# A change to a kernel

A Trainium2 kernel in Tile. Each change is traced through the code before it is run; then its result is given, and at the end why.

## The inputs

From the reference program:

~~~python
D_MODEL = 1024
BATCH = 1
SEQ = 2048
DEPTH = 1
DEC_BATCH = 8
DEC_SEQ = 16
PAST_LEN = 512
CHUNK = 64
Q_BLOCK = 128
EPS = 1e-6
D_SSD = 512
SSD_HEAD_DIM = 64
N_SSD_HEADS = D_SSD // SSD_HEAD_DIM
N_SSD_GROUPS = 2
SSD_HEADS_PER_GROUP = N_SSD_HEADS // N_SSD_GROUPS
D_STATE = 128
SSD_CONV_W = 4
SSD_CONV_DIM = D_SSD + 2 * N_SSD_GROUPS * D_STATE
D_FOX = 512
FOX_HEAD_DIM = 64
N_FOX_HEADS = D_FOX // FOX_HEAD_DIM
FOX_SCALE = FOX_HEAD_DIM ** -0.5
D_MIX = D_SSD + D_FOX
IN_COLS = D_SSD + SSD_CONV_DIM + N_SSD_HEADS + 3 * D_FOX + N_FOX_HEADS
D_FF = 2816
FFN_CONV_W = 3
kernel_name = 'hymba_ssd_fox_convffn_stream_step'
_drawn_inputs = setup_inputs
def setup_inputs(seed: int = 0) -> dict:
    key = jax.random.key(seed)
    ks = jax.random.split(key, 24)
    f32 = jnp.float32
    nrm = lambda k, shape, s=1.0: jax.random.normal(k, shape, f32) * s
    dt0 = jnp.exp(jax.random.uniform(ks[12], (DEPTH, N_SSD_HEADS), f32) * (math.log(0.1) - math.log(0.001)) + math.log(0.001))
    return {
        'x_prompt': nrm(ks[0], (BATCH, SEQ, D_MODEL)),
        'x_sample': nrm(ks[1], (DEC_BATCH, DEC_SEQ, D_MODEL)),
        'cache_fox_k': nrm(ks[2], (DEPTH, DEC_BATCH, PAST_LEN, N_FOX_HEADS, FOX_HEAD_DIM)),
        'cache_fox_v': nrm(ks[3], (DEPTH, DEC_BATCH, PAST_LEN, N_FOX_HEADS, FOX_HEAD_DIM)),
        'cache_fox_logf': jax.nn.log_sigmoid(nrm(ks[4], (DEPTH, DEC_BATCH, PAST_LEN, N_FOX_HEADS)) + 3.0),
        'state_ssd': nrm(ks[5], (DEPTH, DEC_BATCH, N_SSD_HEADS, SSD_HEAD_DIM, D_STATE), 0.5),
        'state_ssd_conv': nrm(ks[6], (DEPTH, DEC_BATCH, SSD_CONV_W - 1, SSD_CONV_DIM)),
        'state_ffn_conv': nrm(ks[7], (DEPTH, DEC_BATCH, FFN_CONV_W - 1, 2 * D_FF)),
        'norm1_g': 1.0 + nrm(ks[8], (DEPTH, D_MODEL), 0.02),
        'w_in': nrm(ks[9], (DEPTH, D_MODEL, IN_COLS), D_MODEL ** -0.5),
        'ssd_conv_w': nrm(ks[10], (DEPTH, SSD_CONV_W, SSD_CONV_DIM), SSD_CONV_W ** -0.5),
        'ssd_conv_b': nrm(ks[11], (DEPTH, SSD_CONV_DIM), 0.02),
        'ssd_dt_bias': dt0 + jnp.log(-jnp.expm1(-dt0)),
        'ssd_a_log': jnp.log(jax.random.uniform(ks[13], (DEPTH, N_SSD_HEADS), f32, 1.0, 16.0)),
        'ssd_d': 1.0 + nrm(ks[14], (DEPTH, N_SSD_HEADS), 0.1),
        'ssd_norm_g': 1.0 + nrm(ks[15], (DEPTH, D_SSD), 0.02),
        'fox_f_bias': jax.random.uniform(ks[16], (DEPTH, N_FOX_HEADS), f32, 1.0, 5.0),
        'w_out': nrm(ks[17], (DEPTH, D_MIX, D_MODEL), D_MIX ** -0.5),
        'norm2_g': 1.0 + nrm(ks[18], (DEPTH, D_MODEL), 0.02),
        'w_up': nrm(ks[19], (DEPTH, D_MODEL, 2 * D_FF), D_MODEL ** -0.5),
        'ffn_conv_w': nrm(ks[20], (DEPTH, FFN_CONV_W, 2 * D_FF), FFN_CONV_W ** -0.5),
        'ffn_conv_b': nrm(ks[21], (DEPTH, 2 * D_FF), 0.02),
        'w_down': nrm(ks[22], (DEPTH, D_FF, D_MODEL), D_FF ** -0.5),
        'final_norm_g': 1.0 + nrm(ks[23], (D_MODEL,), 0.02),
    }
def setup_inputs(seed=0):
    import zlib
    import numpy as np
    out = dict(_drawn_inputs(seed))
    spreads = {}
    factors = {'cache_fox_logf': 8.203,
     'ssd_norm_g': 3.718,
     'norm2_g': 2.874,
     'ffn_conv_b': 4.457,
     'final_norm_g': 8.437}
    for name, (base, spread) in spreads.items():
        noise = np.random.default_rng([zlib.crc32(name.encode()), seed]).standard_normal(out[name].shape)
        drawn = base * np.exp(spread * noise) if base else spread * noise
        out[name] = __import__('jax').numpy.asarray(drawn.astype(out[name].dtype))
    for name, factor in factors.items():
        out[name] = (out[name] * factor).astype(out[name].dtype)
    return out
~~~

## The kernel

This version passes the check below. Parts that the changes do not touch are left out, as marked.

~~~python
from contextlib import ExitStack
import concourse.bass as bass
import concourse.tile as tile
from concourse import mybir
from concourse.masks import make_identity
from concourse._compat import with_exitstack
F32 = mybir.dt.float32
F32R = mybir.dt.float32r
BF16 = mybir.dt.bfloat16
AF = mybir.ActivationFunctionType
ALU = mybir.AluOpType
AX = mybir.AxisListType
PSUM = bass.MemoryType.PSUM
DRAM = bass.MemoryType.DRAM
P = 128
D = 1024
KT = D // P
SEQ = 2048
NB = 8
NT = 16
PAST = 512
TOK = SEQ + NB * NT
NTILE = TOK // P
SMP = NTILE - 1
H = 8
HD = 64
FF = 2816
NFF = FF // P
EPS = 1e-6
NEG = -1.0e30
C_Z, C_X, C_DT, C_Q, C_K, C_V, C_F = 0, 512, 1536, 1544, 2056, 2568, 3080
PAD1 = 4
PAD2 = 2
NPART = 4
FPARTS = [
    [(0, 384, False), (384, 768, False)],
    [(768, 1152, False), (1152, 1536, False)],
    [(1536, 1920, False), (1920, 2048, True)],
]
GRP = 2
KB = 4
DQ = "sass"
YB = 9
WB = 6
XB = 1
QB = 4
PB = 5
WA = 3
LEAD = 4
def win_width(w, pad):
    return pad + (w[1] - w[0]) + (P if w[2] else 0)
def win_tiles(w):
    return [c for c in range(w[0] // P, w[1] // P)] + ([SMP] if w[2] else [])
@with_exitstack
def hybrid_step(ctx: ExitStack, tc: tile.TileContext, i: dict, o: dict):
    nc = tc.nc
    V, S, G, T = nc.vector, nc.scalar, nc.gpsimd, nc.tensor
    dma, dW, dS, dA = ({"s": nc.sync, "a": nc.scalar, "g": nc.gpsimd}[x].dma_start for x in DQ)
    ctx.enter_context(nc.allow_non_contiguous_dma(reason="small layout moves"))
    dram = ctx.enter_context(tc.tile_pool(name="dram", bufs=1, space=DRAM))
    q1_d = dram.tile([H, 2, HD, SEQ], F32, name="q1_d")
    q2_d = dram.tile([H, 68, SEQ], F32, name="q2_d")
    k1_d = dram.tile([H, 2, HD, SEQ], F32, name="k1_d")
    k2_d = dram.tile([H, 68, SEQ], F32, name="k2_d")
    qs_d = dram.tile([4, P, P], F32, name="qs_d")
    z_d = dram.tile([NTILE, P, 512], F32, name="z_d")
    xb_d = dram.tile([NTILE, P, 8, P], F32, name="xb_d")
    mix_d = dram.tile([NTILE, P, KT, P], F32, name="mix_d")
    h_d = dram.tile([NTILE, P, D], F32, name="h_d")
    ac_d = dram.tile([NTILE, H, P], F32, name="ac_d")
    sf_d = dram.tile([2, NB, H, PAST], F32, name="sf_d")
    kT_d = o["p_fox_kT"]
    const = ctx.enter_context(tc.tile_pool(name="const", bufs=1))
    ident = const.tile([P, P], F32, name="ident")
    make_identity(nc, ident)
    mhalf = const.tile([P, 4], F32, name="mhalf")
    V.memset(mhalf, -0.5)
    B = ExitStack()
    cb = B.enter_context(tc.tile_pool(name="cb", bufs=1, side="right"))
    ones = cb.tile([P, P], F32, name="ones")
    V.memset(ones, 1.0)
    g1c = cb.tile([P, KT], F32, name="g1c")
    nc.scalar.dma_start(g1c, i["g1c"])
    def split(src, hi, lo, heng, leng):
        if heng is S:
            S.copy(hi, src)
        else:
            heng.tensor_copy(hi, src)
        leng.tensor_sub(lo, src, hi.bitcast(F32))
    def split2(src, hi, lo, leng):
        S.copy(hi, src)
        m = src.shape[1] // 2
        for c in (slice(0, m), slice(m, 2 * m)):
            leng.tensor_sub(lo[:, c], src[:, c], hi[:, c].bitcast(F32))
    def rsq(ss, n):
        G.tensor_scalar(ss, ss, 1.0 / n, EPS, op0=ALU.mult, op1=ALU.add)
        G.tensor_tensor(ss, ss, mhalf[:, 0:ss.shape[1]], op=ALU.pow)
    def mm3(ps, whi, wlo, wt, W, n):
        for k in range(n):
            T.matmul(ps[:, :W], whi(k), wt[:, 0, k, :W], start=k == 0, stop=False)
            T.matmul(ps[:, :W], whi(k), wt[:, 1, k, :W], start=False, stop=False)
            T.matmul(ps[:, :W], wlo(k), wt[:, 0, k, :W], start=False, stop=k == n - 1)
    def h3(ap):
        return ap.rearrange("p (h d) -> p h d", h=8)
    def b8(ap):
        return ap.unsqueeze(2).to_broadcast([P, 8, 64])
    A = ExitStack()
    bp = B.enter_context(tc.tile_pool(name="b", bufs=1, side="right"))
    psb = B.enter_context(tc.tile_pool(name="psb", bufs=1, space=PSUM, side="right"))
    ap_ = A.enter_context(tc.tile_pool(name="a", bufs=1, reuse_waits="tile"))
    psa = A.enter_context(tc.tile_pool(name="psa", bufs=1, space=PSUM, reuse_waits="tile"))
    def at(shape, tag, bufs, dt=F32):
        return ap_.tile(shape, dt, tag=tag, name=tag, bufs=bufs)
    def mmt():
        return psa.tile([P, 512], F32, tag="mm", name="mm", bufs=3)
    def tpt():
        return psa.tile([P, 512], F32, tag="mm", name="tp", bufs=3)
    def bt_(shape, tag, bufs, dt=F32):
        return bp.tile(shape, dt, tag=tag, name=tag, bufs=bufs)
    def pss():
        return psb.tile([P, 512], F32, tag="s", name="s", bufs=4)
    wins_of = {}
    def part_windows(p):
        t0 = p * 512
        return [(t0, t0 + 256, False), (t0 + 256, t0 + 512, p == 0)]
    def a_head(p):
        first = p == 0
        prev = wins_of[p - 1][-1] if p else None
        wins_of[p] = []
        todo = []
        for e, w in enumerate(part_windows(p)):
            todo.append((e, w, w[0] // P, 2, PAD1, i["xTw"][w[0] // 256]))
            if w[2]:
                todo.append((e, w, SMP, 1, PAD1 + w[1] - w[0], i["xTs"]))
        def load(e, w, c0, n, col, xsrc):
            xTs = []
            for kk in range(0, KT, 4):
                xT = at([P, 4, 256], "qk" if first and e and n == 2 else "xT", 2)
                dma(xT[:, :, :n * P], xsrc[:, kk:kk + 4])
                xTs.append(xT)
            return xTs
        def sizes_by_columns(n, xTs):
            sq = at([P, 2, 4, 256], "cmw", WA)
            for kk in range(2):
                S.activation(sq[:, kk, :, :n * P], xTs[kk][:, :, :n * P], AF.Square)
            pz = tpt()
            for c in range(n):
                for k in range(KT):
                    T.matmul(pz[:, c:c + 1], sq[:, k // 4, k % 4, c * P:(c + 1) * P], ones[:, 0:1], start=k == 0, stop=k == KT - 1)
            ss = at([P, 2], "ss", 4)
            V.tensor_scalar(ss[:, 0:n], pz[:, 0:n], 1.0 / D, EPS, op0=ALU.mult, op1=ALU.add)
            G.tensor_tensor(ss[:, 0:n], ss[:, 0:n], mhalf[:, 0:n], op=ALU.pow)
            return [ss[:, c:c + 1] for c in range(n)]
        def sizes(c):
            ss = at([P, 2], "ss", 4)
            for hf in range(2):
                xt = at([P, 512], "xt", XB)
                dA(xt, i["xr"][c][:, hf * 512:(hf + 1) * 512])
                S.activation(xt, xt, AF.Square, accum_out=ss[:, hf:hf + 1])
            V.tensor_add(ss[:, 0:1], ss[:, 0:1], ss[:, 1:2])
            rsq(ss[:, 0:1], D)
            return ss[:, 0:1]
        def diagonals(ss):
            dgs = []
            for x in ss:
                dg = at([P, P], "dg", 2)
                S.activation(dg, ident, AF.Identity, scale=x)
                dgs.append(dg)
            return dgs
        def rows(e, w, c0, n, col, xsrc, xTs, dgs):
            N = n * P
            if col == PAD1:
                W = win_width(w, PAD1)
                wt = at([P, 2, KT, W], f"nT{e}", 1, F32R)
                if not e and first:
                    V.memset(wt[:, :, :, 0:PAD1].bitcast(F32), 0.0)
                else:
                    pw, pt = wins_of[p][0] if e else prev
                    ed = PAD1 + pw[1] - pw[0]
                    V.tensor_copy(wt[:, :, :, 0:PAD1], pt[:, :, :, ed - PAD1:ed].bitcast(F32))
                wins_of[p].append((w, wt))
            wt = wins_of[p][e][1]
            pr = tpt()
            for c in range(n):
                T.matmul(pr[:, c * P:(c + 1) * P], ones, dgs[c], start=True, stop=True)
            for kk in range(0, KT, 4):
                xT = xTs[kk // 4]
                for k in range(4):
                    V.scalar_tensor_tensor(xT[:, k, :N], xT[:, k, :N], g1c[:, kk + k:kk + k + 1], pr[:, :N],
                                           op0=ALU.mult, op1=ALU.mult)
                split(xT[:, :, :N], wt[:, 0, kk:kk + 4, col:col + N], wt[:, 1, kk:kk + 4, col:col + N], S,
                      V if kk else G)
                if not kk:
                    yield
        if first:
            for t in todo:
                xTs = load(*t)
                dgs = diagonals(sizes_by_columns(t[3], xTs))
                yield
                for _ in rows(*t, xTs, dgs):
                    pass
                yield
            return
        xTs = load(*todo[0])
        ss = [sizes(todo[0][2] + c) for c in range(4)]
        yield
        dgs = diagonals(ss[0:2])
        yield
        yield from rows(*todo[0], xTs, dgs)
        xTs = load(*todo[1])
        dgs = diagonals(ss[2:4])
        yield
        yield from rows(*todo[1], xTs, dgs)
        yield
    def gates(p, dtf):
        n = 5 if p == 0 else 4
        cs = [SMP] if p == 0 else []
        t = at([P, 5, 16], "g_t", 1)
        u = at([P, 5, 16], "g_u", 1)
        s = at([P, 5, 16], "g_s", 1)
# ... lines 221 to 227 left out
        V.tensor_scalar_add(s, u, 2.0)
        V.reciprocal(s, s)
        V.tensor_mul(s, s, u)
        V.tensor_mul(z, s, s)
        V.tensor_scalar_mul(ac, z, 1.0 / 17)
        for m in (15, 13, 11, 9, 7, 5, 3):
            V.scalar_tensor_tensor(ac, ac, 1.0 / m, z, op0=ALU.add, op1=ALU.mult)
        V.scalar_tensor_tensor(ac, ac, 1.0, s, op0=ALU.add, op1=ALU.mult)
        V.tensor_scalar_max(t, t, 0.0)
        V.scalar_tensor_tensor(t, ac, 2.0, t, op0=ALU.mult, op1=ALU.add)
        ld = at([P, 5, 16], "g_ld", 1)[:, :n]
        V.tensor_mul(ld[:, :, 0:8], t[:, :, 0:8], abc[:, None, :].to_broadcast([P, n, 8]))
# ... lines 240 to 246 left out
        pc = tpt()
        T.matmul(pc[:, 0:64], tri, ld[:, 0:4].rearrange("p c x -> p (c x)"), start=True, stop=True)
        T.matmul(pc[:, 128:192], ones, ld[:, 0:4].rearrange("p c x -> p (c x)"), start=True, stop=True)
        if p == 0:
            T.matmul(pc[:, 64:80], btri, ld[:, 4], start=True, stop=True)
            T.matmul(pc[:, 192:208], blk2, ld[:, 4], start=True, stop=True)
        ct = at([P, 2, 5, 16], "g_ct", 1)[:, :, :n]
        V.tensor_copy(ct, pc[:, 0:256].rearrange("p (a c x) -> p a c x", a=2, x=16)[:, :, :n])
        tp_ = at([P, 5, 8], "g_tp", 1)[:, :n]
        V.tensor_sub(tp_, ct[:, 1, :, 0:8], ct[:, 0, :, 0:8])
        regs = [(slice(0, 4), slice(4 * p, 4 * p + 4))] + ([(slice(4, 5), slice(SMP, SMP + 1))] if p == 0 else [])
        for a, b in regs:
            V.tensor_copy(dt_t[:, b], t[:, a, 0:8])
# ... lines 260 to 265 left out
        V.tensor_copy(an[:, 0:8 * n].rearrange("p (c h) -> p c h", h=8), ct[:, 0, :, 0:8])
        pr = tpt()
        T.transpose(pr[0:8 * n, 0:P], an[:, 0:8 * n], ident)
        ar = at([40, P], "g_ar", 1)
        V.tensor_copy(ar[0:8 * n], pr[0:8 * n, 0:P])
        dS(ac_d[4 * p:4 * p + 4].rearrange("c h p -> (c h) p"), ar[0:32])
        if p == 0:
            dS(ac_d[SMP], ar[32:40])
        nf = at([P, 4, 8], "g_nf", 1)
        for c in range(4):
            V.scalar_tensor_tensor(nf[:, c], ct[:, 0, c, 8:16], -1.0, car, op0=ALU.mult, op1=ALU.subtract)
            V.tensor_add(car, car, ct[:, 1, c, 8:16])
        nh = at([P, 2, 32], "g_nh", 1, F32R)
        split(nf.rearrange("p c h -> p (c h)"), nh[:, 0], nh[:, 1], V, V)
        yield
        for a in range(2):
            pr = tpt()
            for c in range(4):
                T.transpose(pr[0:8, c * P:(c + 1) * P], nh[:, a, c * 8:(c + 1) * 8].bitcast(F32), ident)
            fr = at([8, 512], "g_2k", 1)
            V.tensor_copy(fr, pr[0:8])
            dS(k2_d[:, 64 + a, p * 512:(p + 1) * 512], fr)
        yield
# ... lines 289 to 292 left out
        pd = tpt()
        T.matmul(pd[:, 0:64], ones, dm.rearrange("p b h -> p (b h)"), start=True, stop=True)
        S.activation(decs.rearrange("p b h -> p (b h)"), pd[:, 0:64], AF.Exp)
        clf = at([P, 512], "xT", 2)
        dma(clf[:, 0:256], i["clf"])
        pc = tpt()
        T.matmul(pc[:, 0:256], tri, clf[:, 0:256], start=True, stop=True)
        T.matmul(pc[:, 256:512], ones, clf[:, 0:256], start=True, stop=True)
        lcs = pc[:, 0:256].rearrange("p (b c h) -> p b c h", c=4, h=8)
        ltt = pc[:, 256:512].rearrange("p (b c h) -> p b c h", c=4, h=8)
# ... lines 303 to 305 left out
        for c in range(4):
            V.scalar_tensor_tensor(snf[:, :, :, c], lcs[:, :, c, :], -1.0, cto, op0=ALU.mult, op1=ALU.subtract)
            V.tensor_add(cto, cto, ltt[:, :, c, :])
        snh = at([P, 2, 256], "g_2k", 1, F32R)
        split(snf.rearrange("p b h c -> p (b h c)"), snh[:, 0], snh[:, 1], V, V)
        yield
        pr = tpt()
        for a in range(4):
            T.transpose(pr[:, a * P:(a + 1) * P], snh[:, a // 2, (a % 2) * P:(a % 2 + 1) * P].bitcast(F32), ident)
        snr = at([P, 512], "xT", 2)
        V.tensor_copy(snr, pr)
        for a in range(4):
            dS(sf_d[a // 2, 4 * (a % 2):4 * (a % 2) + 4].rearrange("b h (c p) -> (b h c) p", p=P), snr[:, a * P:(a + 1) * P])
        ow8 = at([P, 8, NB], "g_ow8", 1)
        V.tensor_mul(ow8, cto.rearrange("p b h -> p h b"), blkb[:, None, :].to_broadcast([P, 8, NB]))
        ow = at([P, 8], "g_ow", 1)
        V.tensor_reduce(ow, ow8, op=ALU.add, axis=AX.X)
        V.scalar_tensor_tensor(ow, ct[:, 0, 4, 8:16], -1.0, ow, op0=ALU.mult, op1=ALU.subtract)
        owh = at([P, 2, 8], "g_owh", 1, F32R)
        split(ow, owh[:, 0], owh[:, 1], V, V)
        yield
        pr = tpt()
        for a in range(2):
            T.transpose(pr[0:8, a * P:(a + 1) * P], owh[:, a].bitcast(F32), ident)
        V.tensor_copy(nfs, pr[0:8, 0:256].rearrange("p (a t) -> p a t", a=2))
    def a_body(p):
        wins = wins_of[p]
        def proj_tm(src, n, use):
            wm = []
# ... lines 335 to 354 left out
        def use_v(half):
            def f(ps, c):
                vt = at([P, 256], "ev", 3)
                S.copy(vt, ps[:, 0:256])
                dS(o["v"][c][:, half * 256:(half + 1) * 256], vt)
                if half == 1:
                    V.tensor_copy(dtf[:, 4 if c == SMP else c % 4], ps[:, 256:272])
            return f
        def use_z(half):
            def f(ps, c):
                th = at([P, 256], "ev", 3)
                S.activation(th, ps[:, 0:256], AF.Tanh, scale=0.5)
                zt = at([P, 256], "ev", 3)
                V.scalar_tensor_tensor(zt, th, 1.0, ps[:, 0:256], op0=ALU.add, op1=ALU.mult)
                dS(z_d[c][:, half * 256:(half + 1) * 256], zt)
            return f
# ... lines 371 to 374 left out
        def load_cm(ct):
            raw = at([P, 4 * 272], "craw", 2)
            dW(raw[:, 0:D], i["w_cm"][ct])
            wc = at([P, 2, KT, P], "cmw", WA, F32R)
            split2(raw[:, 0:D].rearrange("p (k c) -> p k c", c=P), wc[:, 0], wc[:, 1], G)
            return wc
        def proj_cm(ct, use, pad):
            wc = load_cm(ct)
            for w, wt in wins:
                W = win_width(w, PAD1) - PAD1 + pad
# ... lines 385 to 459 left out
    def ssd_chunk(c):
        smp = c == SMP
        xb = bt_([P, 8, P], "xb", 1)
        dma(xb, xb_d[c])
        zt = bt_([P, 512], "zt", 1)
# ... lines 465 to 473 left out
        for g in range(2):
            T.matmul(pb[:, 256 + g * P:256 + (g + 1) * P], xb[:, 4 + g], xb[:, 6 + g], start=True, stop=True)
        yield
        bs = bt_([P, 512], "bs", 1)
# ... lines 478 to 496 left out
        py = pss()
        for h in range(8):
            for hf in range(2):
                T.matmul(py[hf * 64:(hf + 1) * 64, h * 64:(h + 1) * 64], sg[:, h, hf * 64:(hf + 1) * 64],
                         xd[:, h * 64:(h + 1) * 64], start=True, stop=True)
        yield
        V.tensor_add(yt, yt, py)
        po = pss()
        if not smp:
            for g in range(2):
                T.matmul(po[:, g * 256:(g + 1) * 256], xb[:, 6 + g], sst[:, g * 256:(g + 1) * 256], start=True, stop=True)
            pn = pss()
            for g in range(2):
                T.matmul(pn[:, g * 256:(g + 1) * 256], bt[:, g * P:(g + 1) * P], xe[:, g * 256:(g + 1) * 256], start=True, stop=True)
            V.tensor_mul(h3(sst), h3(sst), b8(dec[:, c]))
            V.tensor_add(sst, sst, pn)
        else:
            for b in range(NB):
# ... lines 515 to 518 left out
                V.tensor_copy(cm.rearrange("p g (t b) -> p g t b", b=NB)[:, :, :, b],
                              xb[:, 6:8].rearrange("p g (t b) -> p g t b", b=NB)[:, :, :, b])
                xeb = bt_([P, 512], "pr", PB)
                V.tensor_scalar_mul(xeb, xe, blkb[:, b:b + 1])
                yield
                for g in range(2):
                    T.matmul(po[:, g * 256:(g + 1) * 256], cm[:, g], s0[:, g * 256:(g + 1) * 256],
                             start=b == 0 and g == 0, stop=b == NB - 1 and g == 1, skip_group_check=True)
                pn = pss()
                for g in range(2):
                    T.matmul(pn[:, g * 256:(g + 1) * 256], bt[:, g * P:(g + 1) * P], xeb[:, g * 256:(g + 1) * 256],
                             start=True, stop=True)
                V.tensor_mul(h3(s0), h3(s0), b8(decs[:, b]))
                V.tensor_add(s0, s0, pn)
# ... lines 533 to 535 left out
        V.tensor_add(yt, yt, xd)
        V.scalar_tensor_tensor(yt, yt, 0.5, zt, op0=ALU.mult, op1=ALU.mult)
        yield
        ss = bt_([P, 2], "ss", 2)
# ... lines 540 to 543 left out
        for g in range(2):
            gs = slice(g * 256, (g + 1) * 256)
            V.scalar_tensor_tensor(yt[:, gs], yt[:, gs], ss[:, g:g + 1], ngB[:, gs], op0=ALU.mult, op1=ALU.mult)
        yield
        pt = pss()
# ... lines 549 to 552 left out
        if c == SMP - 1:
            dS(o["p_ssdT"], sst)
    def load_k(h, kb):
        k12 = bt_([P, 2, 528], "k12", KB, F32R)
        cc = slice(kb * 512, (kb + 1) * 512)
        dma(k12[:, 0, 0:512].bitcast(F32), k1_d[h].rearrange("a d k -> (a d) k")[:, cc])
        dma(k12[0:68, 1, 0:512].bitcast(F32), k2_d[h, :, cc])
        return k12
    def load_ks(h, kb):
        ks = bt_([P, 512], "ks", 3, F32R)
        dma(ks[0:68].bitcast(F32), k2_d[h, :, kb * 512:(kb + 1) * 512])
        return ks
    def load_v(h, kb):
        vr = bt_([P, 4, P], "v", 3)
        e = h % 2 * HD
        G.memset(vr[:, :, HD - e:2 * HD - e], 1.0)
        dma(vr[:, :, e:e + HD], o["v"][4 * kb:4 * kb + 4, :, h * HD:(h + 1) * HD].rearrange("c p d -> p c d"))
        return vr
    def load_q(h, qb):
        q12 = bt_([P, 2, 512], "q12", QB, F32R)
        cc = slice(qb * 512, (qb + 1) * 512)
        dma(q12[:, 0].bitcast(F32), q1_d[h].rearrange("a d k -> (a d) k")[:, cc])
        dma(q12[0:68, 1].bitcast(F32), q2_d[h, :, cc])
        return q12
    mhs = [cb.tile([P, 4, 68], F32R, name=f"mh{e}") for e in range(2)]
    for mh in mhs:
        V.memset(mh[:, :, 0:64].bitcast(F32), 0.0)
        V.memset(mh[:, :, 64:66].bitcast(F32), 1.0)
    def s_phase(h, qb, done, rest):
        q12 = load_q(h, qb)
        nm = bt_([P, 4, 4], "nm", 2)
        n = 0
        for kb in range(qb + 1):
            ks = load_ks(h, kb)
            for qi in range(4):
                if n == 2 and rest:
                    rest.pop()()
                n += 1
                W = (qi + 1) * P if kb == qb else 512
                ps = pss()
                qs = slice(qi * P, (qi + 1) * P)
                T.matmul(ps[:, :W], q12[0:68, 1, qs], ks[0:68, :W], start=True, stop=kb != qb)
                if kb == qb:
                    T.matmul(ps[:, W - P:W], identb, maskT, start=False, stop=True)
                V.tensor_reduce(nm[:, qi, kb:kb + 1], ps[:, :W], op=ALU.max, axis=AX.X, negate=True)
                yield
        nb = qb + 1
        if nb > 1:
            M = bt_([P, 4], "M", 2)
            V.tensor_reduce(M, nm[:, :, :nb], op=ALU.min, axis=AX.X)
        else:
            M = nm[:, :, 0]
        mh = mhs[h % 2]
        split(M, mh[:, :, 66], mh[:, :, 67], V, V)
        def shift():
            pt = pss()
            for c in range(4):
                T.transpose(pt[0:68, c * P:(c + 1) * P], mh[:, c].bitcast(F32), ident)
            V.tensor_copy(q12[64:68, 1], pt[64:68])
            done.append(q12)
        rest.append(shift)
    pv_ins = []
    late, chores, exps = [], [], []
    def weigh(pv, vr, jj, of, pr, first, last, end):
        m = T.matmul(pv[:, of:512], vr[:, jj], pr[:, :512 - of], start=first, stop=last)
        pv_ins.append(m.ins)
        if last:
            end()
    def t_phase(h, qb, q12, yl, dn):
        pv = []
        order = [qb] + list(range(qb))
        def end():
            e = h % 2
            rs, ot = slice(e * 64, e * 64 + 64), slice(64 - e * 64, 128 - e * 64)
            S.copy(yl[rs], pv[0][rs])
            S.copy(dn[rs], pv[0][ot])
            if e:
                for a in range(4):
                    chores.append(lambda cc=slice(a * P, (a + 1) * P): V.reciprocal(dn[:, cc], dn[:, cc]))
                chores.append(norm)
        def norm():
            V.tensor_mul(yl, yl, dn)
            dS(mix_d[4 * qb:4 * qb + 4, :, 4 + h // 2, :].rearrange("c p t -> p c t"), yl.rearrange("p (c t) -> p c t", t=P))
        for kb in order:
            kk = load_k(h, kb)
            vr = load_v(h, kb)
            for jj in range(4):
                of = jj * P if kb == qb else 0
                W = 512 - of
                js = slice(jj * P, (jj + 1) * P)
                ps = pss()
                T.matmul(ps[:, :W], kk[:, 0, js], q12[:, 0, of:], start=True, stop=False)
                T.matmul(ps[:, :W], kk[0:68, 1, js], q12[0:68, 1, of:], start=False, stop=kb != qb)
                if kb == qb:
                    T.matmul(ps[:, 0:P], maskT, identb, start=False, stop=True)
                pr = bt_([P, 528], "pr", PB)
                exps.append(S.activation(pr[:, :W], ps[:, :W], AF.Exp).ins)
                first = kb == qb and jj == 0
                while len(late) >= (3 if late and late[0][0] == "first" else 2):
                    kind, a, x = late.pop(0)
                    if kind == "first":
                        a.append(psb.tile([P, 512], F32, tag="pv", name="pv", bufs=1))
                    weigh(a[0], *x)
                late.append(("first" if first else "", pv, (vr, jj, of, pr, first, kb == order[-1] and jj == 3, end)))
                yield
    def t_rest():
        while late:
            kind, a, x = late.pop(0)
            weigh(a[0], *x)
        while chores:
            chores.pop(0)()
    def attention():
        done, rest = [], []
        heads = [(p, h) for p in range(NPART) for h in range(H)]
        size = [4 * (p + 1) for p, h in heads]
        def scores():
            for p, h in heads:
                yield from s_phase(h, p, done, rest)
            rest.pop()()
        ahead = scores()
        at_s, cum = 0, 0
        for n, (p, h) in enumerate(heads):
            if h % 2 == 0:
                yl = bt_([P, 512], "yl", 2)
                dn = bt_([P, 512], "rdb", 2)
            if n == 0:
                for _ in range(size[0] + LEAD):
                    next(ahead, None)
                    at_s += 1
                    yield None
            k = 0
            nxt = size[n + 1] if n + 1 < len(heads) else 0
            for _ in t_phase(h, p, done[n], yl, dn):
                k += 1
                if chores:
                    chores.pop(0)()
                while at_s < cum + size[n] + nxt * k // size[n] + LEAD:
                    next(ahead, None)
                    at_s += 1
                yield p
            cum += size[n]
            while len(done) <= n + 1 < len(heads):
                next(ahead, None)
        t_rest()
    def sample_attention():
        ex = bt_([P, 8, NT], "yt", 1)
        keep = bt_([P, NT], "keep", 1)
        G.affine_select(ex, bh3, pattern=[[-NT, 8], [-1, NT]], compare_op=ALU.is_ge, fill=0.0, base=0, channel_multiplier=1)
        V.tensor_reduce(keep, ex.rearrange("p h t -> p t h"), op=ALU.add, axis=AX.X)
        sm = bt_([P, NT], "sm", 1)
        V.tensor_scalar(sm, keep, 1.0, -NEG, op0=ALU.subtract, op1=ALU.mult)
        eh = bt_([64, P], "zt", 1, F32R)
        V.memset(eh.bitcast(F32), 0.0)
# ... lines 706 to 712 left out
        HW = (PAST + NT) // 2
        par = bt_([P, 2], "par", 1)
        for e in range(2):
            V.tensor_reduce(par[:, e:e + 1], bh3[:, :, 0].rearrange("p (j e) -> p e j", e=2)[:, e], op=ALU.add, axis=AX.X)
        qTs = bt_([P, 4, P], "xd", 1)
        dma(qTs, qs_d.rearrange("j p t -> p j t"))
# ... lines 719 to 722 left out
        for e in range(2):
            rs = slice(e * 64, (e + 1) * 64)
            for j in range(4):
                V.tensor_copy(qbd[rs, :, j, e * NT:(e + 1) * NT], qTs[rs, j].rearrange("p (t b) -> p b t", b=NB))
        for b in range(NB):
# ... lines 728 to 743 left out
            for e in range(2):
                cc = slice(e * HW, (e + 1) * HW)
                for j in range(4):
                    T.matmul(ps[e][32 * j:32 * j + 32, :HW], qbd[:, b, j], kT[j][:, cc], start=True, stop=False,
                             tile_position=(0, 32 * j))
                T.matmul(ps[e][:, :HW], eh, nfb[:, cc], start=False, stop=True)
            yield
            V.tensor_add(ps[1][:, HW - NT:HW], ps[1][:, HW - NT:HW], sm)
            nm = bt_([P, 8], "snm", 2)
            for e in range(2):
                V.tensor_reduce(nm[:, e:e + 1], ps[e][:, :HW], op=ALU.max, axis=AX.X, negate=True)
            V.tensor_tensor(nm[:, 2:3], nm[:, 0:1], nm[:, 1:2], op=ALU.min)
            pr = bt_([P, PAST + NT], "pr", PB)
            for e in range(2):
                S.activation(pr[:, e * HW:(e + 1) * HW], ps[e][:, :HW], AF.Exp, bias=nm[:, 2:3], accum_out=nm[:, 3 + e:4 + e])
            V.tensor_add(nm[:, 5:6], nm[:, 3:4], nm[:, 4:5])
            V.reciprocal(nm[:, 5:6], nm[:, 5:6])
            V.tensor_scalar_mul(nm[:, 6:8], par, nm[:, 5:6])
            yield
            pk = pss()
            for c in range(4):
                T.transpose(pk[:, c * P:(c + 1) * P], pr[:, c * P:(c + 1) * P], ident)
            pT = bt_([P, 512], "pr", PB)
            S.copy(pT, pk)
            pk = pss()
            T.transpose(pk[0:NT, 0:P], pr[:, PAST:], ident)
            pt5 = bt_([NT, P], "bs", 1)
            V.tensor_copy(pt5, pk[0:NT, 0:P])
# ... lines 772 to 790 left out
    def out_weights():
        raws = {}
        def load(k):
            raws[k] = op.tile([P, D], F32, tag="raw", name="raw", bufs=2)
            dma(raws[k], i["w_out"][0, k * P:(k + 1) * P, :])
        load(0)
        load(1)
        yield ("wait", 3)
        for k in range(KT):
            w = op.tile([P, 2, D], F32R, tag="wo", name="wo", bufs=KT)
# ... lines 801 to 803 left out
            if k + 2 < KT:
                load(k + 2)
            yield ("wait", 2)
    def out_proj(c, after=None):
        mr = op.tile([P, KT, P], F32, tag="raw", name="raw", bufs=2)
        mx = op.tile([P, 2, KT, P], F32R, tag="mx", name="mx", bufs=2)
        for ks in ([slice(0, KT - 1), slice(KT - 1, KT)] if 12 <= c < 16 else [slice(0, KT)]):
            dA(mr[:, ks], mix_d[c][:, ks])
            split(mr[:, ks], mx[:, 0, ks], mx[:, 1, ks], S, V)
        y = op.tile([P, D], F32, tag="y", name="y", bufs=1)
        dA(y, i["xr"][c])
        ps = [pso.tile([P, 512], F32, tag="dn", name="dn") for _ in range(2)]
        def part(e, k):
            cc = slice(e * 512, (e + 1) * 512)
            T.matmul(ps[e], mx[:, 0, k], wo[k][:, 0, cc], start=k == 0, stop=False)
            T.matmul(ps[e], mx[:, 0, k], wo[k][:, 1, cc], start=False, stop=False)
            T.matmul(ps[e], mx[:, 1, k], wo[k][:, 0, cc], start=False, stop=k == KT - 1)
# ... lines 821 to 837 left out
    def prep(w, early=False):
        W = win_width(w, PAD2)
        wt = nTp.tile([P, 2, KT, W], F32R, tag="nT", name="nT")
# ... lines 841 to 847 left out
        for c in win_tiles(w):
            col = PAD2 + c * P - w[0] if c != SMP else sb
            nt = tp.tile([P, D], F32, tag="nt", name="nt")
            ss = tp.tile([P, 2], F32, tag="ss", name="ss")
            if early:
                dA(nt, h_d[c])
                for e in range(2):
                    jk = tp.tile([P, 512], F32, tag="ac0", name="ac")
# ... lines 856 to 858 left out
            else:
                src = yp.tile([P, D], F32, tag="y", name="y")
# ... lines 861 to 865 left out
            for kk in range(2):
                ptt = psm.tile([P, 4, P], F32, tag="mm", name="tp")
# ... lines 868 to 871 left out
    def load_w(src):
        raw = rp.tile([P, D], F32, tag="raw", name="raw")
        dW(raw, src)
        wr = bp3.tile([P, 2, D], F32R, tag="w", name="wr", bufs=WB)
        split(raw, wr[:, 0], wr[:, 1], S, G)
        return wr
    def up(f, wg, ht, base, w, wt):
        W = win_width(w, PAD2)
# ... lines 880 to 882 left out
        for e in range(2):
            ct = f + e * NFF
            ps = psm.tile([P, 512], F32, tag="mm", name="mm")
            wc = wg[e].rearrange("p a (k c) -> p a k c", c=P)
            mm3(ps, lambda k: wc[:, 0, k, :], lambda k: wc[:, 1, k, :], wt, W, KT)
            ac = tp.tile([P, 512], F32, tag=f"ac{e}", name="ac")
# ... lines 889 to 904 left out
    def down(g, tiles):
        for n, c in enumerate(tiles):
            for e in range(2):
                cc = slice(e * 512, (e + 1) * 512)
                ps = psd.tile([P, 512], F32, tag="dn", name="dn")
                ts_ = slice(n * P, (n + 1) * P)
                for x, (ht, wd) in enumerate(g):
                    T.matmul(ps, ht[:, 0, ts_], wd[:, 0, cc], start=x == 0, stop=False)
                    T.matmul(ps, ht[:, 0, ts_], wd[:, 1, cc], start=False, stop=False)
                    T.matmul(ps, ht[:, 1, ts_], wd[:, 0, cc], start=False, stop=x == len(g) - 1)
                V.tensor_add(ys_[c][:, cc], ys_[c][:, cc], ps)
    def finish(c):
        y = ys_.pop(c)
        nt = tp.tile([P, D], F32, tag="nt", name="nt")
        ss = tp.tile([P, 2], F32, tag="ss", name="ss")
        S.activation(nt, y, AF.Square, accum_out=ss[:, 0:1])
        rsq(ss[:, 0:1], D)
        for e in range(2):
            cc = slice(e * 512, (e + 1) * 512)
            V.scalar_tensor_tensor(y[:, cc], y[:, cc], ss[:, 0:1], gfB[:, cc], op0=ALU.mult, op1=ALU.mult)
            dS(o["y"][c][:, cc], y[:, cc])
    def ffn_part(x):
        part = FPARTS[x]
# ... lines 928 to 930 left out
        for f0 in range(0, NFF, GRP):
            fs = range(f0, f0 + GRP)
            hts, wgs = {}, {}
            def begin(f):
                hts[f] = bp3.tile([P, 2, len(tiles) * P], F32R, tag="ht", name="ht", bufs=4)
                wgs[f] = [load_w(i["w_up"][f + e * NFF]) for e in range(2)]
            def one_up(f, k):
                return up(f, wgs[f], hts[f], k * len(win_tiles(part[0])) * P, *wins[k])
            if f0 == 0 or f0 + GRP >= NFF:
                for f in fs:
                    begin(f)
                    ins = one_up(f, 0)
                if f0 == 0 and x == 0:
                    with tc.issue_after(ins):
                        for c in tiles:
                            ys_[c] = yp.tile([P, D], F32, tag="y", name="y")
                            dA(ys_[c], h_d[c])
                if f0 == 0 and x > 0:
                    prep(part[1])
                    wins.append(nwin[-1])
                for f in fs:
                    one_up(f, 1)
# ... lines 953 to 957 left out
            g = [(hts[f], load_w(i["w_down"][0, f * P:(f + 1) * P, :])) for f in fs]
            if f0 + GRP >= NFF and not last:
                prep(FPARTS[x + 1][0])
            down(g, tiles)
# ... lines 962 to 965 left out
    head0 = a_head(0)
    next(head0)
    next(head0)
    tri = cb.tile([P, P], F32, name="tri")
    G.affine_select(tri, ones, pattern=[[1, P]], compare_op=ALU.is_ge, fill=0.0, base=0, channel_multiplier=-1)
    blkb = cb.tile([P, NB], F32, name="blkb")
    V.tensor_reduce(blkb, ident.rearrange("p (t b) -> p b t", b=NB), op=ALU.add, axis=AX.X)
    blk2 = cb.tile([P, NT, NB], F32, name="blk2")
    V.tensor_copy(blk2, blkb[:, None, :].to_broadcast([P, NT, NB]))
    blk2 = blk2.rearrange("p t b -> p (t b)")
    btri = cb.tile([P, P], F32, name="btri")
    G.affine_select(btri, blk2, pattern=[[1, P]], compare_op=ALU.is_ge, fill=0.0, base=0, channel_multiplier=-1)
    o3 = ones.rearrange("p (b t) -> p b t", t=NT)
    bh3 = cb.tile([P, 8, NT], F32, name="bh3")
    G.affine_select(bh3, o3, pattern=[[-NT, 8], [0, NT]], compare_op=ALU.is_ge, fill=0.0, base=0, channel_multiplier=1)
    G.affine_select(bh3, bh3, pattern=[[NT, 8], [0, NT]], compare_op=ALU.is_ge, fill=0.0, base=NT - 1, channel_multiplier=-1)
    identb = cb.tile([P, P], BF16, name="identb")
    V.tensor_copy(identb, ident)
    maskT = cb.tile([P, P], BF16, name="maskT")
    V.memset(maskT, 0.0)
    G.affine_select(maskT, maskT, pattern=[[-1, P]], compare_op=ALU.is_ge, fill=NEG, base=0, channel_multiplier=1)
    cw1 = cb.tile([P, 8, 5], F32, name="cw1")
    dma(cw1, i["cw1"])
    V.tensor_scalar_mul(cw1, cw1, 0.5)
    b16 = cb.tile([P, 16], F32, name="b16")
    dma(b16[:, 0:8], i["ssd_dt_bias"][0:1, :].to_broadcast([P, 8]))
    dma(b16[:, 8:16], i["fox_f_bias"][0:1, :].to_broadcast([P, 8]))
    abc = cb.tile([P, 8], F32, name="abc")
# ... lines 994 to 996 left out
    dbc = cb.tile([P, 8], F32, name="dbc")
    dma(dbc, i["ssd_d"][0:1, :].to_broadcast([P, 8]))
    ngB = cb.tile([P, 512], F32, name="ngB")
    dma(ngB, i["ssd_norm_g"][0:1, :].to_broadcast([P, 512]))
    cs1 = cb.tile([P, 8, 27], F32, name="cs1")
    dt_t = cb.tile([P, NTILE, 8], F32, name="dt_t")
    acs = cb.tile([P, NTILE, 8], F32, name="acs")
    te = cb.tile([P, NTILE, 8], F32, name="te")
    ea = cb.tile([P, NTILE, 8], F32, name="ea")
    dec = cb.tile([P, 16, 8], F32, name="dec")
    decs = cb.tile([P, NB, 8], F32, name="decs")
    car = cb.tile([P, 8], F32, name="car")
    V.memset(car, 0.0)
    nfs = cb.tile([8, 2, P], F32, name="nfs")
    sst = cb.tile([P, 512], F32, name="sst")
    V.memset(sst, 0.0)
    sc1 = cb.tile([P, 8, 3, NB], F32, name="sc1")
# ... lines 1014 to 1017 left out
            wj = cw1[:, :, j:j + 1].to_broadcast([P, 8, NB])
            if j == 0:
                V.tensor_mul(sc1[:, :, t], s1[:, :, t + j], wj)
            else:
                tmp = at([P, 8, NB], "g_dm", 1)
                V.tensor_mul(tmp, s1[:, :, t + j], wj)
                V.tensor_add(sc1[:, :, t], sc1[:, :, t], tmp)
    def constant_rows():
        cst = bt_([2, 2, 512], "q12", QB)
        V.memset(cst[:, 0], 1.0)
        V.memset(cst[:, 1], 0.0)
        for row, v in ((q2_d[:, 64:66], 0), (q2_d[:, 66:68], 1), (k2_d[:, 66:68], 0)):
            for c in range(4):
                dma(row.rearrange("h r k -> r h k")[:, :, c * 512:(c + 1) * 512], cst[:, v:v + 1].to_broadcast([2, H, 512]))
    def chain(*gs):
        for g in gs:
            yield from g
    def chunks(*cs):
        return chain(*(ssd_chunk(c) for c in cs))
    def part_steps(p):
        body = bodies[p]
        hd = a_head(p + 1) if p + 1 < NPART else None
        for k, c in enumerate(body):
            if c is None:
                break
            if k in (12, 40) and hd:
                next(hd)
            yield c
        if not hd:
            return
        next(hd)
        yield ("wait", 1)
        next(hd)
        yield ("wait", 3)
        next(hd)
        yield ("wait", 1)
        next(hd)
        bodies.append(a_body(p + 1))
        for c in bodies[p + 1]:
            if c is None:
                return
            yield c
    def out_steps():
        A.close()
        open_out()
        yield from out_weights()
        for c in [SMP] + list(range(11)):
            yield from out_proj(c)
    F = ExitStack()
    O = ExitStack()
    def open_out():
        nonlocal tp, op, pso
        tp = F.enter_context(tc.tile_pool(name="t3", bufs=2, reuse_waits="tile"))
        op = O.enter_context(tc.tile_pool(name="op", bufs=1, reuse_waits="tile"))
        pso = O.enter_context(tc.tile_pool(name="pso", bufs=3, space=PSUM, reuse_waits="tile"))
    fill = [(0, 157.0, 20), (1, 140.0, 80), (2, 140.0, 172), (3, 69.0, 216), (4, 132.0, 318)]
    sides = {0: (sample_attention, 5 * NB + 1), 1: (lambda: chunks(SMP, 0, 1, 2), 49), 2: (lambda: chunks(3, 4, 5, 6, 7), 51),
             3: (lambda: chunks(*range(8, 16)), 81)}
    with tc.manual_schedule(engines={nc.tensor.engine}):
        bodies = [a_body(0)]
        for k, c in enumerate(bodies[0]):
            if c is None:
                break
            if k < 4:
                next(head0)
            if k == 12:
                constant_rows()
# ... lines 1085 to 1089 left out
        for u in att:
            if u is None:
                credit += 3.0
            else:
# ... lines 1094 to 1101 left out
                while given < total * cnt // (32 * (u + 1)):
                    next(side, None)
                    given += 1
                if hold:
                    hold -= 1
                    continue
                if gen is not None:
                    start = fill[stage - 1][2] if stage else 0
                    credit += fill[stage][1] / (fill[stage][2] - start)
            while gen is not None and credit > 0 and not hold:
                c = next(gen, None)
                if c is None:
                    stage += 1
# ... lines 1115 to 1119 left out
        for _ in side:
            pass
        if gen is not None:
            for _ in gen:
                pass
    B.close()
    one = F.enter_context(tc.tile_pool(name="o3", bufs=1, side="right", reuse_waits="tile"))
    g2B = one.tile([P, D], F32, name="g2B")
    dA(g2B, i["norm2_g"][0:1, :].to_broadcast([P, D]))
    yp = F.enter_context(tc.tile_pool(name="y3", bufs=YB, side="right", reuse_waits="tile"))
    nTp = F.enter_context(tc.tile_pool(name="nT2", bufs=2, side="right", reuse_waits="tile"))
    psm = F.enter_context(tc.tile_pool(name="psm3", bufs=5, space=PSUM, side="right", reuse_waits="tile"))
    for w, cs in zip(FPARTS[0], ((11, 12, 13), (14, 15))):
        prep(w, True)
        for c in cs:
            for _ in out_proj(c, None if c >= 12 else pv_ins[-1]):
                pass
    gfB = one.tile([P, D], F32, name="gfB")
    dA(gfB, i["final_norm_g"].rearrange("(a d) -> a d", a=1).to_broadcast([P, D]))
    cw2 = one.tile([P, 2 * NFF, 4], F32, name="cw2")
    dA(cw2, i["cw2"])
    s2 = tp.tile([P, 2 * NFF, 2, NB], F32, tag="nt", name="s2")
    dA(s2, i["st2"])
    sc2 = one.tile([P, 2 * NFF, 2, NB], F32, name="sc2")
    tm2 = tp.tile([P, 2 * NFF, NB], F32, tag="ac0", name="tm2")
# ... lines 1145 to 1149 left out
    cs2 = one.tile([P, 2 * NFF, 18], F32, name="cs2")
    O.close()
    rp = F.enter_context(tc.tile_pool(name="r3", bufs=3, reuse_waits="tile"))
    bp3 = F.enter_context(tc.tile_pool(name="b3", bufs=1, reuse_waits="tile"))
    psd = F.enter_context(tc.tile_pool(name="psd3", bufs=3, space=PSUM, reuse_waits="tile"))
# ... lines 1155 to 1157 left out
def _lay_in(x):
    import numpy as np
    x = {k: np.asarray(v) for k, v in x.items()}
    def tiles_cm(w):
        n = w.shape[1] // P
        return w.reshape(KT, P, n, P).transpose(2, 1, 0, 3)
    def tiles_tm(w):
        return w.reshape(KT, P, w.shape[1]).transpose(1, 0, 2)
# ... lines 1166 to 1168 left out
    a = {
# ... lines 1170 to 1172 left out
        "w_cm": np.concatenate([tiles_cm(w[:, C_Q:C_K]), tiles_cm(w[:, C_K:C_V]), tiles_cm(w[:, C_X:C_DT])]).reshape(16, P, D),
        "w_tm0": tiles_tm(np.concatenate([w[:, C_V + 256:C_F], w[:, C_DT:C_Q], w[:, C_F:]], axis=1)),
        "w_tm": np.stack([tiles_tm(w[:, c:c + 256]) for c in (C_V, C_Z, C_Z + 256)]),
        "w_up": tiles_cm(x["w_up"][0]).reshape(2 * NFF, P, D),
        "g1c": x["norm1_g"][0].reshape(KT, P).T,
        "cw1": np.concatenate([x["ssd_conv_w"][0], x["ssd_conv_b"]]).reshape(5, 8, P).transpose(2, 1, 0),
        "cw2": np.concatenate([x["ffn_conv_w"][0], x["ffn_conv_b"]]).reshape(4, 2 * NFF, P).transpose(2, 1, 0),
# ... lines 1180 to 1189 left out
_OUTS = [("y", (NTILE, P, D)), ("v", (NTILE, P, 512)), ("p_fox_kT", (4, P, SEQ)), ("s_fox_kT", (4, P, P)),
# ... lines 1191 to 1193 left out
    def sample(a):
        return a.reshape(NT, NB, *a.shape[1:]).swapaxes(0, 1)
# ... lines 1196 to 1210 left out
def kernel(**inputs):
# ... lines 1212 to 1216 left out
    arrays, ins, outs = {}, {}, {}
    for name, a in _lay_in(inputs).items():
        arrays[f"in_{name}"] = a
        ins[name] = nc.dram_tensor(f"in_{name}", a.shape, _mybir.dt.from_np(a.dtype), kind="ExternalInput").ap()
    for name, shape in _OUTS:
        outs[name] = nc.dram_tensor(f"out_{name}", shape, _mybir.dt.float32, kind="ExternalOutput").ap()
# ... lines 1223 to 1227 left out
~~~

## The check

Each version is built for the chip and then run in the instruction-level simulator with its race detector on. The run must end, and the outputs must be finite and agree with the reference within bounds. A version can fail by a data race, a semaphore race, a deadlock, NaN or inf, wrong values, a read of memory that it has not written, or a refusal by the build. The simulator fills memory that was never written with NaN and refuses most reads of bytes that still belong to an earlier tile. Tile gives a tile its slot at its first write; tiles of one tag take their slots in the order in which the code first writes them, while other ready work may be reordered; a deadlock over slots is found when the kernel is built. The race detector takes semaphore waits and drains, with what follows from them, as order. Queue order serves between TensorE's matmuls and transposes, except in the row-tile case below; on another engine it does not order a compute instruction's write after an earlier compute instruction's read, whatever the distance. It also counts as data races, when nothing orders them, two engines on one PSUM bank and 32-partition quadrant, reads included; two matmuls from different row tiles of one tiling mode into one bank and quadrant; and two Pool instructions in which different Q7 cores both read or both write the same 16 partitions, the cores being counted from each operand's start partition. A wait on an engine's compute instruction covers its earlier compute instructions. Most reads of SBUF or PSUM bytes last written under another tensor's name are refused, padding included.

## Change 1, to the kernel above

~~~diff
--- before.py
+++ after.py
@@ -119,7 +119,7 @@
         return bp.tile(shape, dt, tag=tag, name=tag, bufs=bufs)
     def pss():
         return psb.tile([P, 512], F32, tag="s", name="s", bufs=4)
-    wins_of = {}
+    wins_of, maxs = {}, []
     def part_windows(p):
         t0 = p * 512
         return [(t0, t0 + 256, False), (t0 + 256, t0 + 512, p == 0)]
@@ -186,8 +186,11 @@
             for kk in range(0, KT, 4):
                 xT = xTs[kk // 4]
                 for k in range(4):
-                    V.scalar_tensor_tensor(xT[:, k, :N], xT[:, k, :N], g1c[:, kk + k:kk + k + 1], pr[:, :N],
-                                           op0=ALU.mult, op1=ALU.mult)
+                    with ExitStack() if first else tc.issue_after(maxs[-1]):
+                        V.scalar_tensor_tensor(xT[:, k, :N], xT[:, k, :N], g1c[:, kk + k:kk + k + 1], pr[:, :N],
+                                               op0=ALU.mult, op1=ALU.mult)
+                    if k == 1 and not first:
+                        yield
                 split(xT[:, :, :N], wt[:, 0, kk:kk + 4, col:col + N], wt[:, 1, kk:kk + 4, col:col + N], S,
                       V if kk else G)
                 if not kk:
@@ -594,7 +597,7 @@
                 T.matmul(ps[:, :W], q12[0:68, 1, qs], ks[0:68, :W], start=True, stop=kb != qb)
                 if kb == qb:
                     T.matmul(ps[:, W - P:W], identb, maskT, start=False, stop=True)
-                V.tensor_reduce(nm[:, qi, kb:kb + 1], ps[:, :W], op=ALU.max, axis=AX.X, negate=True)
+                maxs.append(V.tensor_reduce(nm[:, qi, kb:kb + 1], ps[:, :W], op=ALU.max, axis=AX.X, negate=True).ins)
                 yield
         nb = qb + 1
         if nb > 1:
@@ -628,8 +631,11 @@
             S.copy(dn[rs], pv[0][ot])
             if e:
                 for a in range(4):
-                    chores.append(lambda cc=slice(a * P, (a + 1) * P): V.reciprocal(dn[:, cc], dn[:, cc]))
+                    chores.append(lambda cc=slice(a * P, (a + 1) * P): recip(dn[:, cc]))
                 chores.append(norm)
+        def recip(x):
+            with tc.issue_after(maxs[-1]):
+                V.reciprocal(x, x)
         def norm():
             V.tensor_mul(yl, yl, dn)
             dS(mix_d[4 * qb:4 * qb + 4, :, 4 + h // 2, :].rearrange("c p t -> p c t"), yl.rearrange("p (c t) -> p c t", t=P))
@@ -1045,13 +1051,8 @@
             yield c
         if not hd:
             return
-        next(hd)
-        yield ("wait", 1)
-        next(hd)
-        yield ("wait", 3)
-        next(hd)
-        yield ("wait", 1)
-        next(hd)
+        for _ in hd:
+            yield ("wait", 1)
         bodies.append(a_body(p + 1))
         for c in bodies[p + 1]:
             if c is None:
~~~

### Trace

**1. The hunks.**
- `wins_of, maxs = {}, []` adds a Python list and no memory.
- In `rows`, each V multiply sits inside `ExitStack()` or `tc.issue_after(maxs[-1])`, and a yield follows k == 1 when not `first`. This touches tags "xT" (2 slots), "mm" (3 PSUM slots) and `nT{e}`.
- In `s_phase`, the reduction's `.ins` is appended to `maxs`. Operands stay the same.
- In `t_phase`, the four reciprocal chores go through `recip`, behind `maxs[-1]`. This touches "rdb".
- In `part_steps`, four `next(hd)` with waits 1, 3, 1 become a loop that waits 1 after every yield.

**2. Can `maxs[-1]` meet an empty list?**
For part 0, `with ExitStack() if first else tc.issue_after(maxs[-1])` evaluates only the first arm, so nothing is indexed.

For parts 1 to 3, `rows` starts on the third `next(hd)`, inside `part_steps`, which the printed code advances after an `att` unit. Before its first `yield None`, `attention` does `next(ahead, None)`. That runs `s_phase` to its first yield, one line after the append.

`recip` is called from chores, and `end()` fills those at a head's last `weigh`, long after the first reduction. The list is filled. Lines 1085 to 1089 are left out, but reaching `rows` also needs the rest of body 0.

**3. Is the object right, and does the context leak over a yield?**
`S.activation(...).ins` and `m.ins` are taken in the same way from other engines, and `issue_after` records a NoSync edge to such an instruction on its own engine. Both ends here are V. The new `yield` is dedented outside the `with`, so no side or attention instruction is traced inside the block.

**4. Can the edges form a cycle?**
Each edge runs from an instruction being traced to one traced earlier. A cycle would need that earlier max to wait on something later.

A max needs its `ps` (tag "s", 4 slots), its `nm`, and matmuls on `ks` and `q12`. Score matmuls stand in program order in the manual TensorE schedule. An older "s" tile's max or Exp is traced before the later tile that reuses its slot.

Take a middle trip: head 1's chores pop one per unit in head 2 or later. Each reciprocal follows the newest score max, about LEAD = 4 units ahead. That max needs neither `dn` nor `yl`. "yl" and "rdb" have 2 slots each, and norm of pair 0 is traced during pair 1, before pair 2's first write. The edge delays release but does not reverse it.

For `rows`, the max needs no "nT", "xT" or "mm" tile. No back edge appears.

**5. Does the longer life of `pr` or `xT` starve a tag?**
`pr` in `rows` is one of 3 "mm" tiles and now lives across three yields instead of one. During those yields attention and the sides run. The visible side and attention tiles come from `bp` and `psb`, while "mm", "xT" and "dg" belong to `ap_` and `psa`.

`part_steps` is suspended inside `for _ in hd`, so the a-phase body does not advance between these yields. `load(todo[1])` still follows the last use of todo[0]'s two tiles. No extra tile is claimed.

**6. Does `hd` do the same work?**
Yields by hand for p ≥ 1: sizes (1), diagonals (2), then for rows 0 kk 0 k 1 (3), kk 0 end (4), kk 4 k 1 (5). Next comes the rest of rows 0 with the load and diagonals of todo[1] (6). Rows 1 gives (7), (8), (9), and the final yield is (10).

Steps k = 12 and 40 take two, and the loop takes eight. The old code had six yields in all: two plus four. The loop runs to StopIteration, so every split into `wt` is traced before `a_body(p + 1)` is appended. All columns are written. Were k = 40 never reached, the loop would still drain.

**7. The removed waits.**
The removed holds are 1 + 3 + 1 = 5 units; the new ones are 8 × 1. These are Python pacing, not semaphores, and Tile derives ordering from program order. The question is whether a_body(p+1) is traced before attention loads part p+1.

For heads 0 to 6 of part 0 the target is `cum + size[n] + nxt * k // size[n] + LEAD`, which is u + 8 at unit u. It first exceeds 32 at u = 25, so `load_q(0, 1)` is traced there. `fill[0]` ends at 20. Similarly, part 2 is reached at unit 85 (fill 80) and part 3 at 177 (fill 172).

A held unit executes `continue` before credit is added, so three more holds postpone the stage by three credit units. With 5 holds, 20 + 5 touches 25; with 8 it would pass it, if the whole 157 were needed and nothing else forced progress. The 8 None units, however, add 24 credit in advance, worth about three units at 157/20.

**8. Is that margin decidable?**
The step costs yielded by `a_body`, the handling of a tuple, and lines 1094 to 1101 and 1115 to 1119 are left out. Stage 1's printed allowance, 60 credit units after stage 0 plus its 5 old holds, would by the same sum already pass 85. So passing 85 by this sum need not be a fault: the 140 figure may be above the true cost, an unseen line may drain the generator, or head 0's store may be traced before the stage ends.

Step 7's "would pass it" is therefore not established; it remains a risk. If it happened by so many units that head 0's store was not yet traced, `load_q` would read `q1_d` columns that no earlier instruction had written.

**9. Data and banks.**
V still reads `pr` from one PSUM operand, with `xT` and `g1c` in SBUF. The multiplies and reciprocals have the same operands as before. Values are untouched. NoSync edges remove no semaphore; the true dependencies are still tracked by Tile, so delaying V on a PSUM bank keeps its release after the last read.

**10. Weighing.**
No certain fault is visible. The riskiest access is `load_q` for part p+1 after the extra holds, with an uninitialised DRAM read as its failure. What the printed lines offer against it is the initial credit and step 8's inference, which is not full proof. Deadlock is closed by every new edge pointing backward in program order. The forecast is a pass, with a read of unwritten data as the main alternative.

Verdict before the run: it passes the check (chance of passing: 66 in 100).

### Result

The version passed the check. It also gave the right result on a Trainium2 chip.

## Why change 1 passed

A near version deadlocked:

~~~text
DeadlockException: Deadlock detected!
Tile cm_5164 (needed by I-5165, InstMemset from kernel.py::521) is waiting for a slot of tag 'cm' (without tag= or offset=, a tile's tag is its name) of pool 'b' (bufs=1); all of that tag's slots are held by cm_5100.
Tile nT0_4684 (needed by I-4685, InstTensorCopy from kernel.py::180) is waiting for a slot of tag 'nT0' (without tag= or offset=, a tile's tag is its name) of pool 'a' (bufs=1); all of that tag's slots are held by nT0_2718.
Tile xb_5880 (needed by I-5881, InstDMACopy from kernel.py::466) is waiting for a slot of tag 'xb' (without tag= or offset=, a tile's tag is its name) of pool 'b' (bufs=1); all of that tag's slots are held by xb_4705.
[cut]
~~~

From that version to this one:

~~~diff
--- before.py
+++ after.py
@@ -1052,11 +1052,6 @@
         if not hd:
             return
-        next(hd)
-        yield ("wait", 1)
-        next(hd)
-        yield ("wait", 3)
-        next(hd)
-        yield ("wait", 1)
-        next(hd)
+        for _ in hd:
+            yield ("wait", 1)
         bodies.append(a_body(p + 1))
         for c in bodies[p + 1]:
~~~

The place that could most easily have broken is the count of steps taken from `a_head`. For p > 0 it used to yield six times, and `part_steps` took six: two at `k in (12, 40)` and four `next(hd)`. The new `if k == 1 and not first: yield` adds two yields per `rows` call, which makes ten. `for _ in hd:` runs to exhaustion, so both windows are traced and appended before `bodies.append(a_body(p + 1))`.

The near version kept four `next(hd)`. Its sixth step stops after the second load and `diagonals(ss[2:4])`, so `rows(*todo[1], ...)` never starts and `wins_of[p]` holds one window. The next part's `prev = wins_of[p - 1][-1]` is then an `nT0` tile instead of `nT1`. The new `nT0` (one slot) gets its first write from `V.tensor_copy(wt[:, :, :, 0:PAD1], pt[:, :, :, ed - PAD1:ed]...)`, whose source is the old `nT0`. That copy needs the slot which its own source holds.

This fits "nT0_4684 (needed by I-4685, InstTensorCopy ...)" held by nT0_2718. The message does not name the source tile, but the printed `a_head` and `part_steps` fix it as the old `nT0`; the `cm` and `xb` waits are likely followers. The rule is the message's: a tile waits while its tag's slots are held. The step count comes from the code. In the kernel before the change six steps matched six yields.

The trace in hindsight. The forecast was right. Step 6 decided it: ten yields, eight left for the loop, and "every split into `wt` is traced before `a_body(p + 1)` is appended". It did not follow what a fixed count would do to `wins_of` and `prev`, and step 10 ranked `load_q` as the riskiest access instead of this drain. Step 4 has one false number: the newest score max is not about LEAD = 4 units ahead but about a head's size plus LEAD, which is the u + 8 of step 7 in part 0; its conclusion does not depend on it. Step 10's "Deadlock is closed by every new edge pointing backward in program order" is too strong: the near version has the same edges and deadlocked over a slot, so the drain of step 6 was needed as well. Steps 7 and 8 rested on left-out lines for the handling of the waits, the step costs and the end of a stage. The result settles their doubt: with eight holds instead of five, no read of unwritten `q1_d` was reported. It also confirms step 4 that the `issue_after` edges close no cycle.

To carry over. When a yield is added inside a generator that a caller advances by a fixed number of `next()` calls, recount the yields against the calls, and follow what the code left untraced would have appended, here the window that the next part takes as `prev`.
